# A change to a kernel

A Trainium2 kernel in raw Bass. Each change is traced through the code before it is run; then its result is given, and at the end why.

## The inputs

From the reference program:

~~~python
D_MODEL = 2048
BATCH = 1
SEQ = 128
DEPTH = 2
DEC_BATCH = 1
DEC_SEQ = 128
PAST_LEN = 128
GRID_W = 64
HEAD_DIM = 64
BLK = 128
A_HEADS = 8
A_KV_HEADS = 2
A_GROUP = A_HEADS // A_KV_HEADS
WIN = 128
DIFF_HEADS = 4
DIFF_V_DIM = 2 * HEAD_DIM
NA_HEADS = 8
NA_ROWS = 8
NA_COLS = 16
F_GROUPS = 4
F_GROUP_W = 128
N_BRANCH = 4
BR_W = A_HEADS * HEAD_DIM
IN_W = A_HEADS * HEAD_DIM + 2 * A_KV_HEADS * HEAD_DIM + 2 * DIFF_HEADS * 2 * HEAD_DIM + DIFF_HEADS * DIFF_V_DIM + 3 * NA_HEADS * HEAD_DIM + F_GROUPS * F_GROUP_W
N_GROUPS = 4
EXP_PER_GROUP = 4
N_EXPERTS = N_GROUPS * EXP_PER_GROUP
TOP_K = 2
D_EXPERT = 256
ROPE_BASE = 10000.0
EPS = 1e-6
NEG = -1e30
kernel_name = 'hybrid_diffusion_prefix_trunk_step'
F32 = jnp.float32
_drawn_inputs = setup_inputs
def setup_inputs(seed: int = 0) -> dict:
    key = jax.random.key(seed)
    ks = iter(jax.random.split(key, 40))
    def nrm(shape, scale=1.0):
        return jax.random.normal(next(ks), shape, F32) * scale
    D = D_MODEL
    return {
        'x_prompt': nrm((BATCH, SEQ, D)),
        'x_sample': nrm((DEC_BATCH, DEC_SEQ, D)),
        'cache_attn_k': nrm((DEC_BATCH, DEPTH, PAST_LEN, A_KV_HEADS, HEAD_DIM)),
        'cache_attn_v': nrm((DEC_BATCH, DEPTH, PAST_LEN, A_KV_HEADS, HEAD_DIM)),
        'cache_diff_k': nrm((DEC_BATCH, DEPTH, PAST_LEN, DIFF_HEADS, 2, HEAD_DIM)),
        'cache_diff_v': nrm((DEC_BATCH, DEPTH, PAST_LEN, DIFF_HEADS, DIFF_V_DIM)),
        'cache_na_k': nrm((DEC_BATCH, DEPTH, PAST_LEN, NA_HEADS, HEAD_DIM)),
        'cache_na_v': nrm((DEC_BATCH, DEPTH, PAST_LEN, NA_HEADS, HEAD_DIM)),
        'c': nrm((DEC_BATCH, D)),
        'c_ctx': nrm((D,)),
        'w_mod': nrm((DEPTH, D, 6 * D), D ** -0.5),
        'b_mod': nrm((DEPTH, 6 * D), 0.01),
        'norm1_g': 1.0 + nrm((DEPTH, D), 0.05),
        'w_in': nrm((DEPTH, D, IN_W), D ** -0.5),
        'attn_sink': nrm((DEPTH, A_HEADS)),
        'diff_lambda': nrm((DEPTH, 4, HEAD_DIM), 0.1),
        'diff_sub_g': 1.0 + nrm((DEPTH, DIFF_V_DIM), 0.05),
        'na_rpb': nrm((DEPTH, NA_HEADS, 2 * NA_ROWS - 1, 2 * NA_COLS - 1), 0.1),
        'w_branch': nrm((DEPTH, N_BRANCH, BR_W, D), BR_W ** -0.5),
        'w_gate': nrm((DEPTH, D, N_BRANCH * D), D ** -0.5),
        'b_gate': nrm((DEPTH, N_BRANCH * D), 0.01),
        'w_out': nrm((DEPTH, D, D), D ** -0.5),
        'norm2_g': 1.0 + nrm((DEPTH, D), 0.05),
        'w_router_group': nrm((DEPTH, D, N_GROUPS), D ** -0.5),
        'b_router_group': nrm((DEPTH, N_GROUPS), 0.01),
        'w_router_expert': nrm((DEPTH, D, N_EXPERTS), D ** -0.5),
        'b_router_expert': nrm((DEPTH, N_EXPERTS), 0.01),
        'w_exp_gate': nrm((DEPTH, N_EXPERTS, D, D_EXPERT), D ** -0.5),
        'w_exp_up': nrm((DEPTH, N_EXPERTS, D, D_EXPERT), D ** -0.5),
        'w_exp_down': nrm((DEPTH, N_EXPERTS, D_EXPERT, D), D_EXPERT ** -0.5),
        'final_g': 1.0 + nrm((D,), 0.05),
    }
def setup_inputs(seed=0):
    import zlib
    import numpy as np
    out = dict(_drawn_inputs(seed))
    spreads = {}
    factors = {'b_gate': 3.48,
     'b_router_group': 3.093,
     'attn_sink': 8.0,
     'na_rpb': 2.879,
     'b_router_expert': 3.01}
    for name, (base, spread) in spreads.items():
        noise = np.random.default_rng([zlib.crc32(name.encode()), seed]).standard_normal(out[name].shape)
        drawn = base * np.exp(spread * noise) if base else spread * noise
        out[name] = __import__('jax').numpy.asarray(drawn.astype(out[name].dtype))
    for name, factor in factors.items():
        out[name] = (out[name] * factor).astype(out[name].dtype)
    return out
~~~

## The kernel

This version passes the check below. Parts that the changes do not touch are left out, as marked.

~~~python
import math
from contextlib import ExitStack
import numpy as np
import concourse.bass as bass
from concourse import mybir
F32 = mybir.dt.float32
F32R = mybir.dt.float32r
U32 = mybir.dt.uint32
I32 = mybir.dt.int32
ALU = mybir.AluOpType
ACT = mybir.ActivationFunctionType
AX = mybir.AxisListType
P = 128
TILES = 2
PROMPT, SAMPLE = 0, 1
COLS = 512
KB = 4
RAW_SLOTS = 4
SPLIT_SLOTS = 2
MOD_SLOTS = 4
HALF = 2
HALVES = KB // HALF
HD = 64
EPS = 1e-6
GRID_W = 64
# ... lines 26 to 30 left out
class Cursor:
    def __init__(self):
        self.at = {}
        self.loop = None
        self.first = False
    def next(self, name):
        k = self.at.get(name, 0)
        self.at[name] = k + 1
        if self.loop is None:
            return k
        register, first, start, rates = self.loop
        return (register - first) * rates.get(name, 0) + k
    def done(self, name):
        k = self.next(name)
        self.at[name] -= 1
        return k
    def parity(self, name, slots):
        return self.at.get(name, 0) % slots
    def rounds(self, engine, count, body):
        start = dict(self.at)
        self.first = True
        body(0)
        self.first = False
# ... lines 54 to 65 left out
def shape_constants():
# ... lines 67 to 73 left out
    fourier = np.concatenate([np.cos(w), np.sin(w)], 1).astype(np.float32)
    ident = np.eye(P, dtype=np.float32)
    back = t // GRID_W * GRID_W + GRID_W - 1 - t % GRID_W
# ... lines 77 to 90 left out
    earlier = (t[:, None] < t[None, :]).astype(np.float32)
# ... lines 92 to 94 left out
    places, at = {}, 0
# ... lines 96 to 99 left out
def trunk(nc, io, places, sizes):
    D = io["x_prompt"].shape[2]
    DEPTH = io["attn_sink"].shape[0]
    NK = D // P
    NE, DE, IN_W = sizes
    NCH = D // COLS
    MODS = 6 * D // COLS
    UPC = NK // KB
    FIRST = 2 * D // COLS
    def mod_stage(l, stage):
# ... lines 110 to 120 stand in the diff
    IN_CHUNKS = IN_W // COLS
    IN_REST = IN_W - IN_CHUNKS * COLS
    GROUP_N = 4
# ... lines 124 to 129 stand in the diff
        def place(name, shape, dtype=F32, at=None):
            size = 4 * int(np.prod(shape[1:]))
            where = spot[0] if at is None else at
            t = nc.alloc_sbuf_tensor_at(name, shape, dtype, offset=where)
            if at is None:
                spot[0] += (size + 31) // 32 * 32
            return t
        raw_w = place("raw_w", [P, RAW_SLOTS, KB, COLS])
        high_w = place("high_w", [P, SPLIT_SLOTS, KB, COLS], F32R)
        low_w = place("low_w", [P, SPLIT_SLOTS, KB, COLS], F32R)
# ... lines 140 to 143 left out
        by_slot = place("by_slot", [P, NK, 2 * P], at=spot[0] - 32768)
# ... lines 145 to 147 left out
        region = spot[0]
# ... lines 149 to 155 left out
        gate_row = place("gate_row", [P, TILES, D], at=mix)
# ... lines 157 to 161 left out
        ones_at = spot[0] - 8192
# ... lines 163 to 165 left out
        full_at = spot[0] - 4096
        full = place("full", [P, 2, COLS], at=full_at)
        cache_bc = place("cache_bc", [P, 2, 512])
        unsort = place("unsort", [P, GROUP_N, TILES, P], F32R, at=spot[0] - 4096)
# ... lines 170 to 181 left out
        sinks = place("sinks", [P, DEPTH, A_H])
        small = place("small", [P, 128])
        spans = place("spans", [P, 2, NE], I32, at=spot[0] - 256)
# ... lines 185 to 191 stand in the diff
        sorted_high = place("sorted_high", [P, TILES, COLS], F32R, at=ones_at)
        sorted_low = place("sorted_low", [P, TILES, COLS], F32R, at=full_at)
# ... lines 194 to 200 stand in the diff
        sum_sq, rstd = small[:, 0:2], small[:, 2:4]
        lam_sum, lam_exp, lam = small[:, 4:6], small[:, 6:8], small[:, 8:9]
        top = small[:, 16:24]
# ... lines 204 to 212 left out
        fourier = constant("fourier")
        fold = const[:, places["fold"][0]:places["fold"][0] + 2]
        banks = [ctx.enter_context(nc.psum_tensor(f"bank{i}", [P, 512], F32)) for i in range(8)]
        turn_banks, mod_bank = banks[5:7], banks[7]
        back_banks = (turn_banks, (banks[4], mod_bank))
        def sem(name):
            return ctx.enter_context(nc.semaphore(name))
        raw_in = [sem(f"raw_in{i}") for i in range(RAW_SLOTS)]
        high_ready, unit_used = sem("high_ready"), sem("unit_used")
        low_ready = [sem(f"low_ready{i}") for i in range(RAW_SLOTS)]
        chunk_read, gate_ready = sem("chunk_read"), sem("gate_ready")
        mod_in = [sem(f"mod_in{i}") for i in range(MOD_SLOTS)]
        mod_used, mod_copied, mod_turned, mod_stored = sem("mod_used"), sem("mod_copied"), sem("mod_turned"), sem("mod_stored")
        hid_turned, hid_high_ready, hid_stored = sem("hid_turned"), sem("hid_high_ready"), sem("hid_stored")
        start_in, start_turned, cond_sig, cond_ready = sem("start_in"), sem("start_turned"), sem("cond_sig"), sem("cond_ready")
        pick_in, pick_ready, vectors_in = sem("pick_in"), sem("pick_ready"), sem("vectors_in")
        bg_in, bg_clear, bg_high, bg_ready = sem("bg_in"), sem("bg_clear"), sem("bg_high"), sem("bg_ready")
        squares, mean_ready, root_ready, normed_ready = sem("squares"), sem("mean_ready"), sem("root_ready"), sem("normed_ready")
        norm_turned, norm_full, norm_high, norm_low = sem("norm_turned"), sem("norm_full"), sem("norm_high"), sem("norm_low")
        roped = sem("roped")
        cache_a_in, cache_bc_in, hankel_in, lam_in_s, router_in = sem("cache_a_in"), sem("cache_bc_in"), sem("hankel_in"), sem("lam_in_s"), sem("router_in")
        lam_sum_ready, lam_exp_ready = sem("lam_sum_ready"), sem("lam_exp_ready")
        hankel_ready = sem("hankel_ready")
        f_first, f_copied, f_second = sem("f_first"), sem("f_copied"), sem("f_second")
        qk_turned, qk_ready = sem("qk_turned"), sem("qk_ready")
        scored, top_ready, exp_ready, weights_ready = sem("scored"), sem("top_ready"), sem("exp_ready"), sem("weights_ready")
        p_turned, p_ready, pv_done, out_high, out_low = sem("p_turned"), sem("p_ready"), sem("pv_done"), sem("out_high"), sem("out_low")
        sub_squares, sub_mean, sub_root, sub_ready, sub_turned = sem("sub_squares"), sem("sub_mean"), sem("sub_root"), sem("sub_ready"), sem("sub_turned")
        diag_ready, row_summed, row_ready = sem("diag_ready"), sem("row_summed"), sem("row_ready")
        merged_turned, merged_high, merged_low = sem("merged_turned"), sem("merged_high"), sem("merged_low")
        routed, route_top, route_exp, comb_ready = sem("routed"), sem("route_top"), sem("route_exp"), sem("comb_ready")
        gate_diag_ready = sem("gate_diag_ready")
        final_in, final_scaled, out_stored, cache_stored = sem("final_in"), sem("final_scaled"), sem("out_stored"), sem("cache_stored")
# ... lines 246 to 254 stand in the diff
            return [(b, t) for b in "ABC" for t in (SAMPLE, PROMPT)]
        def q_blocks(b):
            return 4
# ... lines 258 to 278 left out
        def unit(name, i):
# ... lines 280 to 282 left out
        def _(sp):
            at = Cursor()
            def load(src, width=COLS):
                slot = at.parity("unit", RAW_SLOTS)
                at.next("unit")
                need(sp, low_ready[slot], at.next(f"in{slot}") * HALVES)
                sp.dma_start(raw_w[:, slot, :, 0:width], src).then_inc(raw_in[slot], 16)
            def load_mod(l, c):
                for j in range(UPC):
                    slot = at.parity("mod_unit", MOD_SLOTS)
                    need(sp, mod_used, at.next("mod_unit") - MOD_SLOTS + 1)
                    sp.dma_start(mod_w[:, slot, :, :], unit("w_mod", (c + l * MODS) * UPC + j)).then_inc(mod_in[slot], 16)
            def load_mods(chunks):
                need(sp, unit_used, (at.done("unit") - UPC) * HALVES if chunks else 0)
                for l, c in chunks:
                    load_mod(l, c)
# ... lines 299 to 320 left out
            for l in range(DEPTH):
                def operands():
# ... lines 323 to 330 left out
                    for qr in range(2):
                        for kr in range(2):
                            first = (l * C_H * (2 * NA_ROWS - 1) + NA_ROWS - 1 - qr + kr) * PAD_W
                            src = bass.AP(tensor=rpb.tensor, offset=first,
# ... lines 335 to 376 left out
                def merge():
# ... lines 378 to 381 left out
                def w_out(n):
                    for j in range(UPC):
                        load(unit("w_out", (n + l * NCH) * UPC + j))
                    if at.first:
                        merge()
# ... lines 387 to 393 stand in the diff
                            slot = at.parity("unit", RAW_SLOTS)
                            at.next("unit")
                            need(sp, low_ready[slot], at.next(f"in{slot}") * HALVES)
                            sp.dma_start(raw_w[:, slot, :, :], unit("w_exp_gate_up", (i * 2 + h + l * NE) * UPC + j)).then_inc(raw_in[slot], 16)
# ... lines 398 to 412 left out
        def _(act):
            at = Cursor()
            def split_high(width=COLS):
                slot, part = at.parity("unit", RAW_SLOTS), at.parity("unit", SPLIT_SLOTS)
                u = at.next("unit")
                k = at.next(f"in{slot}")
                act.wait_ge(raw_in[slot], k * 16 + 16)
                for h in range(HALVES):
# ... lines 421 to 426 stand in the diff
            def root_mean_square():
                for t in range(TILES):
                    act.activation(normed[:, t, :], x[:, t, :], ACT.Square, accum_out=sum_sq[:, t:t + 1]).then_inc(squares, 1)
                    act.drain()
                act.wait_ge(mean_ready, at.next("norm") + 1)
                act.activation(rstd, rstd, ACT.Sqrt).then_inc(root_ready, 1)
            def norm():
                for i in range(2 * KB):
                    t, g = i // KB, i % KB
                    act.wait_ge(norm_full, at.next("norm_group") + 1)
                    act.activation(in_high[:, g * KB:(g + 1) * KB, t, :],
                                   full[:, i % 2, :].rearrange("p (k n) -> p k n", n=P), ACT.Copy).then_inc(norm_high, 1)
            act.wait_ge(start_turned, 1)
            act.activation(sig[:, 0, 0:2 * NK], mod_bank[:, 0:2 * NK], ACT.Sigmoid).then_inc(cond_sig, 1)
# ... lines 441 to 443 left out
            act.activation(pick[:, :, :], proj[0:36, 0, 0:4 * P].rearrange("p (b n) -> p b n", b=4), ACT.Copy).then_inc(pick_ready, 1)
            for l in range(DEPTH):
# ... lines 446 to 449 left out
                def copy_proj(col, width, after):
                    at.next("chunk")
                    act.wait_ge(unit_used, (at.done("unit") - after) * HALVES)
                    for t in range(TILES):
                        dst, src = proj[:, t, bass.ds(col, width)], banks[copy_proj.pair * 2 + t][:, 0:width]
                        if isinstance(col, int) and col == AQ:
                            dst = dst.rearrange("p (h a d) -> p a h d", a=2, d=HD)
                            src = src.rearrange("p (a h d) -> p a h d", a=2, d=HD)
# ... lines 458 to 487 left out
                for t in (SAMPLE, PROMPT):
                    n = at.next("fourier")
                    act.wait_ge(f_first, n + 1)
                    for g in range(2):
                        for part, scale in ((0, 1.0 / P), (1, -1.0 / P)):
                            src = banks[g][:, :].rearrange("p (g c n) -> p g c n", g=2, c=2)[:, :, part, :]
# ... lines 494 to 568 left out
                def gates(n):
                    for b in range(4):
                        for j in range(UPC):
                            if b == 0 and j == 2:
# ... lines 573 to 575 left out
                                act.activation(bg_split[:, :], bg_raw[:, :], ACT.Copy).then_inc(bg_high, 1)
# ... lines 577 to 582 left out
                for i in range(2 * KB):
                    t, g = i // KB, i % KB
                    act.wait_ge(merged_turned, at.next("merged") + 1)
                    act.activation(in_high[:, g * KB:(g + 1) * KB, t, :],
                                   turn_banks[i % 2][:, :].rearrange("p (k n) -> p k n", n=P), ACT.Copy).then_inc(merged_high, 1)
                def gate_rows():
                    for i in range(2 * KB):
                        t, g = i // KB, i % KB
                        act.wait_ge(row_summed, at.next("row") + 1)
                        act.activation(gate_row[:, t, g * COLS:(g + 1) * COLS], turn_banks[i % 2][:, :], ACT.Copy).then_inc(row_ready, 1)
# ... lines 593 to 603 left out
                def copy_back(i):
                    act.wait_ge(back_turned, at.next("back_turned") + 1)
                    act.activation(by_token[:, i % 2, i // 2 * COLS:(i // 2 + 1) * COLS], banks[i % 2][:, :], ACT.Copy).then_inc(back_copied, 1)
                for i in range(2):
                    copy_back(i)
                act.wait_ge(route_top, 2 * l + 1)
                for t in range(TILES):
# ... lines 611 to 634 stand in the diff
                                   turn_banks[hid_copy.bank][:, :], ACT.Copy).then_inc(hid_high_ready, 1)
                def window_piece(j, first):
                    at.next("window")
                    if first is not None:
                        act.wait_ge(unit_used, (at.done("unit") - UPC + 1) * HALVES)
                        ks = slice(j * KB, (j + 1) * KB)
                        act.activation(win_high[:, ks, :], by_slot[:, ks, bass.ds(first, P)], ACT.Copy).then_inc(window_high, 1)
                def experts(g):
                    first = None if at.first else act.value_load(spans[0:1, 0, bass.ds(g * PER, 1)], min_val=0, max_val=P)
                    for h in range(PER):
                        later = h or not at.first
# ... lines 646 to 652 stand in the diff
                        if later:
# ... lines 654 to 660 stand in the diff
                at.rounds(act, GROUP_N, experts)
                sigmoids((l * LAYER_CHUNKS + LAYER_CHUNKS - DOWN + 1) % 2, 0, gate_ready, DE)
                hid_copy.bank = 1
                hid_copy(NE - 1)
                first_pair = (l * LAYER_CHUNKS + LAYER_CHUNKS - DOWN) % 2
                def sorted_out(pair, after):
                    n = at.next("sorted_out")
                    act.wait_ge(unit_used, (at.done("unit") - after) * HALVES)
# ... lines 669 to 688 left out
        def _(dve):
            at = Cursor()
            def split_low(width=COLS):
                slot, part = at.parity("unit", RAW_SLOTS), at.parity("unit", SPLIT_SLOTS)
                u = at.next("unit")
                for h in range(HALVES):
                    dve.wait_ge(high_ready, u * HALVES + h + 1)
# ... lines 696 to 701 stand in the diff
                need(dve, mod_turned, m)
                dve.tensor_copy(mod_sums[:, :], mod_bank[:, :]).then_inc(mod_copied, 1)
            def mod_store(layer, c):
# ... lines 705 to 707 left out
                dve.tensor_tensor(own, own, mod_bank[:, 0:8].rearrange("p (k w) -> p k w", w=2), ALU.add).then_inc(mod_stored, 1)
            def mod_step(units):
                if at.done("mod_store") < at.done("mod_copy"):
                    mod_store(*MOD_ORDER[at.done("mod_store")])
                at.at["mod_unit"] = at.done("mod_unit") + units
                if at.done("mod_unit") // UPC > at.done("mod_copy"):
                    mod_copy()
# ... lines 715 to 721 left out
            def norm(l, which, mod_units=0):
# ... lines 723 to 728 left out
                def low(i):
# ... lines 730 to 732 left out
                    dve.tensor_tensor(in_low[:, dst, t, :], full[:, i % 2, :].rearrange("p (k n) -> p k n", n=P),
                                      in_high[:, dst, t, :].bitcast(F32), ALU.subtract).then_inc(norm_low, 1)
# ... lines 735 to 774 left out
            for l in range(DEPTH):
# ... lines 776 to 886 left out
                def merge(pair, b, n, after):
# ... lines 888 to 928 left out
                def gate_rows(first, mod_units):
                    dve.memset(ones[:, :], 1.0)
                    dve.drain()
                    for i in range(2 * KB):
                        t, g = i // KB, i % KB
                        n = at.next("row")
                        need(dve, row_summed, n - 1)
                        for k in range(KB):
                            done = dve.tensor_scalar(full[:, i % 2, k * P:(k + 1) * P], ident,
                                                     mod[:, l, first + g * KB + k, t:t + 1], None, ALU.mult)
                        done.then_inc(diag_ready, 1)
                        mod_step(mod_units)
                    mod_step(0)
# ... lines 942 to 958 left out
                dve.wait_ge(row_ready, at.done("row"))
# ... lines 960 to 964 left out
                dve.wait_ge(routed, l + 1)
# ... lines 966 to 980 left out
                dve.drain()
                groups_of = ranks[:, 0:18].rearrange("p (t n) -> p t n", t=2)
                for t in range(TILES):
# ... lines 984 to 989 stand in the diff
                dve.tensor_scalar(route[:, :, 48:64], route[:, :, 24:40], 1e30, -1e30, ALU.mult, ALU.add)
                dve.tensor_tensor(route[:, :, 24:40], route[:, :, 24:40], route[:, :, 8:24], ALU.mult)
                dve.drain()
# ... lines 993 to 995 left out
                dve.tensor_tensor(route[:, :, 43:44], picked[:, :, 1:2], picked[:, :, 0:1], ALU.subtract).then_inc(route_top, 1)
# ... lines 997 to 1033 left out
                dve.tensor_tensor(route[:, :, 47:48], route[:, :, 46:47], route[:, :, 43:44], ALU.mult)
                dve.drain()
                for t in range(TILES):
                    dve.tensor_scalar(comb[:, t, :], constant("which"), route[:, t, 44:45], route[:, t, 46:47], ALU.is_equal, ALU.mult)
# ... lines 1038 to 1060 stand in the diff
                    dve.wait_ge(gate_ready, n + 1)
                    need(dve, hid_turned, n)
                    for t in range(TILES):
                        dve.scalar_tensor_tensor(prod[:, t, 0:DE], banks[2 * pair + t][:, DE:2 * DE], comb[:, t, bass.ds(e, 1)],
# ... lines 1065 to 1069 left out
                def hid_rest(e, bank):
                    dve.wait_ge(hid_high_ready, at.next("hid") + 1)
                    cols = bass.ds(e * 512, 512)
                    dve.tensor_tensor(hid_low[:, :, :, :].rearrange("p k t n -> p (k t n)")[:, cols], turn_banks[bank][:, :],
                                      hid_high[:, :, :, :].rearrange("p k t n -> p (k t n)")[:, cols].bitcast(F32),
                                      ALU.subtract).then_inc(hid_stored, 1)
                first_pair = (l * LAYER_CHUNKS + LAYER_CHUNKS - DOWN) % 2
                def window_piece(j, first):
                    n = at.next("window")
                    if first is not None:
                        dve.wait_ge(window_high, n + 1)
                        ks = slice(j * KB, (j + 1) * KB)
                        dve.tensor_tensor(win_low[:, ks, :], by_slot[:, ks, bass.ds(first, P)], win_high[:, ks, :].bitcast(F32),
                                          ALU.subtract).then_inc(window_low, 1)
                def experts(g):
                    first = None if at.first else dve.value_load(spans[0:1, 0, bass.ds(g * PER, 1)], min_val=0, max_val=P)
                    for h in range(PER):
                        later = h or not at.first
# ... lines 1088 to 1094 stand in the diff
                                else:
                                    at.next("hidden")
                        if later:
# ... lines 1098 to 1104 stand in the diff
                hidden((first_pair + 1) % 2, NE - 1)
                hid_rest(NE - 1, 1)
                def sorted_rest(pair):
# ... lines 1108 to 1113 left out
                def add_back(n, out):
                    dve.drain()
                    dve.wait_ge(out_back, at.next("add_back") * GROUP_N + GROUP_N)
# ... lines 1117 to 1135 left out
                dve.wait_ge(row_ready, at.done("row"))
# ... lines 1137 to 1146 left out
        def _(pe):
            at = Cursor()
            def chunk(highs, lows, first_block, blocks, width=COLS, bias=None):
                pair = at.parity("chunk", 2)
                need(pe, chunk_read, at.next("chunk") - 1)
                for j in range(blocks // KB):
                    part, slot = at.parity("unit", SPLIT_SLOTS), at.parity("unit", RAW_SLOTS)
# ... lines 1154 to 1170 left out
            def mod_units(units):
                for _ in range(units):
                    slot, j = at.parity("mod_unit", MOD_SLOTS), at.parity("mod_unit", UPC)
# ... lines 1174 to 1186 left out
            def mod_step(units):
                if at.done("mod_unit") // UPC > at.done("mod_turn"):
                    mod_turn()
                mod_units(units)
            def turn(bank, col, src, width=P):
                return pe.transpose(bank[:, col:col + width], src, ident[0:src.shape[0], 0:src.shape[0]])
# ... lines 1193 to 1197 left out
            def norm(mods=0, routes=False):
# ... lines 1199 to 1215 left out
            def gate_rows(mods, diagonal, diagonal_ready):
                for i in range(2 * KB):
                    n = at.next("row")
                    pe.wait_ge(diagonal_ready, 2 * KB * l + i + 1)
                    need(pe, row_ready, n - 1)
                    pe.matmul(turn_banks[i % 2][:, :], ones[:, :], diagonal[:, i % 2, :], start=True, stop=True).then_inc(row_summed, 1)
                    mod_step(mods)
                mod_step(0)
# ... lines 1224 to 1234 left out
            for l in range(DEPTH):
# ... lines 1236 to 1243 left out
                for t in (SAMPLE, PROMPT):
# ... lines 1245 to 1253 left out
                    half = e_buf[:, t, :].rearrange("p (g c n) -> p g c n", g=4, c=2)
                    pe.matmul(banks[4][:, :], fourier[:, 0:P], half[:, :, 0, :], start=True, stop=False)
                    pe.matmul(banks[4][:, :], fourier[:, P:2 * P], half[:, :, 1, :], start=False, stop=True).then_inc(f_second, 1)
                def turn_qk(j):
                    b, t = jobs()[j]
                    row = proj[:, t, :]
# ... lines 1260 to 1282 left out
                def scores(G):
# ... lines 1284 to 1287 left out
                    for r, (q, k, half, head) in enumerate(heads(b, g)):
                        rows = slice(half * HD, (half + 1) * HD)
# ... lines 1290 to 1298 left out
                def turn_weights(G):
# ... lines 1300 to 1304 left out
                    rows = (0, 2) if b == "B" else range(4)
# ... lines 1306 to 1312 left out
                def values(G):
# ... lines 1314 to 1319 left out
                    rows = heads(b, g)
                    n = 0
                    for r in ((0, 2) if b == "B" else range(4)):
# ... lines 1323 to 1325 left out
                        for i, v in enumerate(vals):
# ... lines 1327 to 1329 left out
                            else:
                                half, slot = head % 2, (head // 4 if b == "A" else r // 2)
# ... lines 1332 to 1393 left out
                pe.matmul(banks[4][:, 64:73], earlier, groups_of[:, 0, :], start=True, stop=True)
                pe.matmul(banks[4][:, 73:82], earlier, groups_of[:, 1, :], start=True, stop=False)
                pe.matmul(banks[4][:, 73:82], ones[:, :], groups_of[:, 0, :], start=False, stop=True)
# ... lines 1397 to 1405 stand in the diff
                    need(pe, slots_low, NK // 2 * l + q - 1)
                    for k in range(2):
                        for t in range(TILES):
                            kk = 2 * q + k
# ... lines 1410 to 1436 stand in the diff
                        at.at = dict(start)
                        body(windows)
                    with pe.If(count <= P):
# ... lines 1440 to 1442 left out
                def hid_turn(bank, half):
                    n = at.next("hid")
                    pe.wait_ge(chunk_read, at.done("chunk") - half)
                    need(pe, hid_stored, n - 1)
                    for k in range(2):
                        for t in range(TILES):
                            done = turn(turn_banks[bank], (k * 2 + t) * P, prod[:, t, DE + k * P:DE + (k + 1) * P])
                    done.then_inc(hid_turned, 1)
                def expert_chunk(turned_bank, piece, windows):
                    pair = at.parity("chunk", 2)
# ... lines 1453 to 1458 stand in the diff
                        part, slot = at.parity("unit", SPLIT_SLOTS), at.parity("unit", RAW_SLOTS)
                        at.next("unit")
                        u = at.next(f"split{slot}")
                        for k in range(KB):
                            if k % HALF == 0:
                                pe.wait_ge(low_ready[slot], u * HALVES + k // HALF + 1)
# ... lines 1465 to 1474 left out
                            if k % HALF == HALF - 1:
                                done.then_inc(unit_used, 1)
                def experts(g):
                    for h in range(PER):
                        count = pe.value_load(spans[0:1, 1, bass.ds(g * PER + h, 1)], min_val=0, max_val=2 * P)
                        turned = (h + 1) % 2 if h or not at.first else None
                        if turned is None:
                            at.next("hid")
                        piece = at.next("window") * UPC + 1 if h == 0 else None
# ... lines 1484 to 1489 stand in the diff
                hid_turn(1, 0)
                pe.wait_ge(hid_stored, at.done("hid"))
                def down_units(pair, g, windows):
                    for unit in (2 * g, 2 * g + 1):
                        part, slot = at.parity("unit", SPLIT_SLOTS), at.parity("unit", RAW_SLOTS)
                        at.next("unit")
                        u = at.next(f"split{slot}")
                        for k in range(KB):
                            if k % HALF == 0:
                                pe.wait_ge(low_ready[slot], u * HALVES + k // HALF + 1)
# ... lines 1500 to 1506 left out
                            if k % HALF == HALF - 1:
                                done.then_inc(unit_used, 1)
                def back_products(out, g, windows):
                    order = windows if g == 0 else windows[::-1]
                    for t in range(TILES):
                        for n, z in enumerate(order):
                            rows = unsort_rest[:, t, :] if z else unsort[:, g, t, :]
# ... lines 1514 to 1517 left out
                def back(out, g, sorted_chunks):
# ... lines 1519 to 1522 left out
                def down_pair(i):
                    for h in range(2):
                        for g in range(GROUP_N):
# ... lines 1526 to 1528 left out
                            if g or h or not at.first:
                                back(back_banks[h if g else (h + 1) % 2], (g - 1) % GROUP_N, at.done("chunk") - 1)
                at.rounds(pe, NCH // 2, down_pair)
                back(back_banks[1], GROUP_N - 1, at.done("chunk"))
# ... lines 1533 to 1539 stand in the diff
                    need(pool, row_summed, 2 * KB * (2 * l + 1) + i - 1 if i > 1 else 0)
                    for k in range(KB):
                        done = pool.tensor_scalar(diag[:, i % 2, k * P:(k + 1) * P], ident,
                                                  mod[:, l, 80 + g * KB + k, t:t + 1], None, ALU.mult)
                    done.then_inc(gate_diag_ready, 1)
def kernel(**inputs):
# ... lines 1546 to 1554 left out
    def units(name, w):
# ... lines 1556 to 1583 left out
~~~

## The check

Each version is built for the chip and then run in the instruction-level simulator with its race detector on. The run must end, and the outputs must be finite and agree with the reference within bounds. A version can fail by a data race, a semaphore race, a deadlock, NaN or inf, wrong values, a read of memory that it has not written, or a refusal by the build. The simulator fills memory that was never written with NaN and refuses most reads of bytes that still belong to an earlier tile.

## Change 1, to the kernel above

~~~diff
--- before.py
+++ after.py
@@ -110,11 +110,11 @@
         spans = {"fourier": [(l, FIRST, FIRST + 2)], "attention": [(l, FIRST + 2, MODS - 2)]}
         if l + 1 < DEPTH:
             spans |= {"merge": [(l, MODS - 2, MODS)], "mixer rows": [(l + 1, 0, 2)], "norm": [(l + 1, 2, FIRST - 4)],
-                      "expert rows": [(l + 1, FIRST - 4, FIRST - 2)], "sort": [(l + 1, FIRST - 2, FIRST)]}
+                      "turn back": [(l + 1, FIRST - 4, FIRST)]}
         else:
             spans |= {"norm": [(l, MODS - 2, MODS)]}
         return [(m, c) for m, a, b in spans.get(stage, []) for c in range(a, b)]
-    STAGES = ("fourier", "attention", "merge", "mixer rows", "norm", "expert rows", "sort")
+    STAGES = ("fourier", "attention", "merge", "mixer rows", "norm", "turn back")
     MOD_ORDER = [(0, c) for c in range(FIRST)] + [m for l in range(DEPTH) for s in STAGES for m in mod_stage(l, s)]
     A_H, B_H, C_H = 8, 4, 8
     AQ, AK, AV, BQ, BK, BV, CQ, CK, CV, FF = 0, 512, 640, 768, 1280, 1792, 2304, 2816, 3328, 3840
@@ -124,6 +124,7 @@
     PER = NE // GROUP_N
     DOWN = GROUP_N * NCH
     LAYER_CHUNKS = IN_CHUNKS + 1 + 2 * 4 * NCH + NCH + NE + DOWN
+    EARLY = range(3, 3 + SPLIT_SLOTS * HALVES)
     LAM = [0.8 - 0.6 * math.exp(-0.3 * l) for l in range(DEPTH)]
     with ExitStack() as ctx:
         spot = [(nc.sbuf_base + 31) // 32 * 32]
@@ -185,7 +186,7 @@
         numbers = place("numbers", [P, 3 * P], at=region)
         sort = place("sort", [P, TILES, 2 * P], at=region + 2048)
         ranks = place("ranks", [P, 256], at=region + 4096)
-        diag = place("diag", [P, 2, COLS], at=region + 8192)
+        diag = place("diag", [P, 2, COLS], at=full_at)
         sort_windows = place("sort_windows", [P, TILES, GROUP_N, P], at=region + 12288)
         by_token = place("by_token", [P, TILES, D], at=region + 16384)
         unsort_rest = place("unsort_rest", [P, TILES, P], F32R, at=region + 4 * NE * 4 * TILES * P)
@@ -194,7 +195,7 @@
         comb = place("comb", [P, TILES, 16])
         router_b = place("router_b", [P, DEPTH, 20])
         route = place("route", [P, TILES, 96], at=region + 32768 + 240 * NK)
-        ones = place("ones", [P, P], at=ones_at)
+        ones = place("ones", [P, P], at=ones_at + 4 * 256)
         picked = place("picked", [P, TILES, 8])
         picked_at = place("picked_at", [P, TILES, 8], U32)
         assert spot[0] <= nc.sbuf_usable_end, spot[0] - nc.sbuf_usable_end
@@ -246,9 +247,9 @@
         x_ready = sem("x_ready")
         numbers_in, keys_ready, keys_spread, sort_ready = sem("numbers_in"), sem("keys_ready"), sem("keys_spread"), sem("sort_ready")
         unsort_turned, unsort_ready, comb_sorted = sem("unsort_turned"), sem("unsort_ready"), sem("comb_sorted")
-        comb_taken = sem("comb_taken")
         back_turned, back_copied = sem("back_turned"), sem("back_copied")
         sort_summed, slots_high, slots_low = sem("sort_summed"), sem("slots_high"), sem("slots_low")
+        slots_kept = sem("slots_kept")
         windows_ready, window_high, window_low = sem("windows_ready"), sem("window_high"), sem("window_low")
         out_sorted_high, out_back, added = sem("out_sorted_high"), sem("out_back"), sem("added")
         def jobs():
@@ -387,7 +388,7 @@
                 at.rounds(sp, NCH, w_out)
                 def routing():
                     sp.dma_start(numbers[:, :], io["numbers"]).then_inc(numbers_in, 16)
-                    load_mods(mod_stage(l, "norm") + mod_stage(l, "expert rows") + mod_stage(l, "sort"))
+                    load_mods(mod_stage(l, "norm") + mod_stage(l, "turn back"))
                 def experts(i):
                     for h in range(2):
                         for j in range(UPC):
@@ -421,6 +422,16 @@
                     need(act, unit_used, (u - SPLIT_SLOTS) * HALVES + h + 1)
                     ks = slice(h * HALF, (h + 1) * HALF)
                     act.activation(high_w[:, part, ks, 0:width], raw_w[:, slot, ks, 0:width], ACT.Copy).then_inc(high_ready, 1)
+            def split_early(half):
+                if half == 0:
+                    act.wait_ge(raw_in[at.parity("unit", RAW_SLOTS)], at.done(f"in{at.parity('unit', RAW_SLOTS)}") * 16 + 16)
+                slot, part, u = at.parity("unit", RAW_SLOTS), at.parity("unit", SPLIT_SLOTS), at.done("unit")
+                act.wait_ge(unit_used, (u - SPLIT_SLOTS) * HALVES + half + 1)
+                ks = slice(half * HALF, (half + 1) * HALF)
+                act.activation(high_w[:, part, ks, :], raw_w[:, slot, ks, :], ACT.Copy).then_inc(high_ready, 1)
+                if half == HALVES - 1:
+                    at.next("unit")
+                    at.next(f"in{slot}")
             def mods_done():
                 act.wait_ge(mod_used, mods_done.units)
             mods_done.units = UPC * FIRST
@@ -611,24 +622,28 @@
                     done = act.activation(route[:, t, 64:68], route[:, t, 0:4], ACT.Exp, bias=route[:, t, 41:42],
                                           accum_out=route[:, t, 42:43])
                 done.then_inc(route_exp, 1)
-                for i in range(2, 4):
-                    copy_back(i)
                 act.wait_ge(route_top, 2 * l + 2)
                 act.activation(route[:, :, 43:44], route[:, :, 43:44], ACT.Exp).then_inc(route_exp, 1)
-                for i in range(4, 2 * KB):
+                for i in range(2, 2 * KB):
                     copy_back(i)
-                gate_rows()
+                mods_done.units += UPC * len(mod_stage(l, "norm") + mod_stage(l, "turn back"))
                 for q in range(NK // 2):
                     act.wait_ge(sort_summed, NK // 2 * l + q + 1)
                     src = banks[2 + q % 2][:, :].rearrange("p (k n) -> p k n", k=2)
-                    act.activation(by_slot[:, 2 * q:2 * q + 2, :], src, ACT.Copy)
                     act.activation(win_high[:, 2 * q:2 * q + 2, :], src[:, :, 0:P], ACT.Copy).then_inc(slots_high, 1)
-                act.wait_ge(unsort_turned, l + 1)
-                for h in range(2):
-                    act.activation(unsort[:, 2 * h:2 * h + 2, :, :].rearrange("p g t n -> p (g t n)"), turn_banks[h][:, :], ACT.Copy).then_inc(unsort_ready, 1)
-                act.activation(unsort_rest[:, :, :].rearrange("p t n -> p (t n)"), banks[4][:, 2 * P:(2 + TILES) * P], ACT.Copy).then_inc(unsort_ready, 1)
-                mods_done.units += UPC * len(mod_stage(l, "norm") + mod_stage(l, "expert rows") + mod_stage(l, "sort"))
-                mods_done()
+                    act.activation(by_slot[:, 2 * q:2 * q + 2, :], src, ACT.Copy).then_inc(slots_kept, 1)
+                    if q == EARLY[0]:
+                        mods_done()
+                    if q in EARLY:
+                        split_early((q - EARLY[0]) % HALVES)
+                def unsort_copies():
+                    act.wait_ge(unsort_turned, l + 1)
+                    for h in range(2):
+                        act.activation(unsort[:, 2 * h:2 * h + 2, :, :].rearrange("p g t n -> p (g t n)"), turn_banks[h][:, :], ACT.Copy).then_inc(unsort_ready, 1)
+                    act.activation(unsort_rest[:, :, :].rearrange("p t n -> p (t n)"), mod_bank[:, 0:TILES * P], ACT.Copy).then_inc(unsort_ready, 1)
+                def row_copy(i):
+                    act.wait_ge(row_summed, at.next("row") + 1)
+                    act.activation(gate_row[:, :, :].rearrange("p t n -> p (t n)")[:, bass.ds(i * COLS, COLS)], mod_bank[:, :], ACT.Copy).then_inc(row_ready, 1)
                 def hid_copy(e):
                     act.wait_ge(hid_turned, at.next("hid") + 1)
                     act.activation(hid_high[:, :, :, :].rearrange("p k t n -> p (k t n)")[:, bass.ds(e * 512, 512)],
@@ -646,7 +661,13 @@
                         for j in range(UPC):
                             if h == 0:
                                 window_piece(j, first)
+                            if at.first and h == 0 and j < SPLIT_SLOTS:
+                                at.next(f"in{at.parity('unit', RAW_SLOTS)}")
+                                at.next("unit")
+                                continue
                             split_high()
+                            if at.first and h == 1 and j == 2:
+                                unsort_copies()
                             if j == 1 and later:
                                 sigmoids((l * LAYER_CHUNKS + LAYER_CHUNKS - DOWN + h + 1) % 2, 2, gate_ready, DE)
                         hid_copy.bank = (h + 1) % 2
@@ -654,7 +675,12 @@
                             hid_copy(g * PER + (h - 1))
                         else:
                             at.next("hid")
+                        if h % 2:
+                            row_copy(g * 2 + h // 2)
                         at.next("chunk")
+                at.at["unit"] -= SPLIT_SLOTS
+                for i in range(SPLIT_SLOTS):
+                    at.at[f"in{(at.at['unit'] + i) % RAW_SLOTS}"] -= 1
                 for name, n in (("hid", 1), ("window", UPC)):
                     at.at[name] = at.at.get(name, 0) - n
                 act.wait_ge(sort_ready, l + 1)
@@ -696,6 +722,14 @@
                     ks = slice(h * HALF, (h + 1) * HALF)
                     dve.tensor_tensor(low_w[:, part, ks, 0:width], raw_w[:, slot, ks, 0:width],
                                       high_w[:, part, ks, 0:width].bitcast(F32), ALU.subtract).then_inc(low_ready[slot], 1)
+            def split_early(half):
+                slot, part, u = at.parity("unit", RAW_SLOTS), at.parity("unit", SPLIT_SLOTS), at.done("unit")
+                dve.wait_ge(high_ready, u * HALVES + half + 1)
+                ks = slice(half * HALF, (half + 1) * HALF)
+                dve.tensor_tensor(low_w[:, part, ks, :], raw_w[:, slot, ks, :], high_w[:, part, ks, :].bitcast(F32),
+                                  ALU.subtract).then_inc(low_ready[slot], 1)
+                if half == HALVES - 1:
+                    at.next("unit")
             def mod_copy():
                 m = at.next("mod_copy")
                 dve.wait_ge(mod_used, m * UPC + UPC)
@@ -984,6 +1018,7 @@
                     dve.tensor_scalar(groups_of[:, t, 0:4], constant("which")[:, 0:4], route[:, t, 40:41], None, ALU.is_equal)
                     done = dve.tensor_scalar(groups_of[:, t, 4:9], constant("which")[:, 0:5], route[:, t, 40:41], None, ALU.is_gt)
                 done.then_inc(keys_ready, 1)
+                mod_step(0)
                 for t in range(TILES):
                     dve.tensor_scalar(route[:, t, 24:40], constant("group"), route[:, t, 40:41], None, ALU.is_equal)
                 dve.drain()
@@ -1038,23 +1073,24 @@
                     dve.tensor_scalar(route[:, t, 48:64], constant("which"), route[:, t, 45:46], route[:, t, 47:48], ALU.is_equal, ALU.mult)
                 dve.drain()
                 dve.tensor_tensor(comb[:, :, :], comb[:, :, :], route[:, :, 48:64], ALU.add).then_inc(comb_ready, 1)
-                mod_step(0)
                 for t in range(TILES):
                     for g in range(GROUP_N):
                         done = dve.tensor_scalar(sort_windows[:, t, g, :], numbers[:, 0:P], in_window[:, t, g:g + 1], None, ALU.is_equal)
                 done.then_inc(windows_ready, 1)
+                at.at["row"] += 2 * KB
                 for _ in range(2 * KB):
-                    at.next("row")
-                    mod_step(len(mod_stage(l, "expert rows")) * UPC // (2 * KB))
+                    mod_step(len(mod_stage(l, "turn back")) * UPC // (2 * KB))
                 mod_step(0)
                 for q in range(NK // 2):
-                    dve.wait_ge(slots_high, NK // 2 * l + q + 1)
+                    dve.wait_ge(slots_kept, NK // 2 * l + q + 1)
                     src = banks[2 + q % 2][:, :].rearrange("p (k n) -> p k n", k=2)[:, :, 0:P]
                     dve.tensor_tensor(win_low[:, 2 * q:2 * q + 2, :], src, win_high[:, 2 * q:2 * q + 2, :].bitcast(F32), ALU.subtract).then_inc(slots_low, 1)
-                    mod_step(len(mod_stage(l, "sort")) * UPC // (NK // 2))
-                dve.wait_ge(comb_sorted, l + 1)
-                dve.tensor_copy(comb[:, :, :].rearrange("p t e -> p (t e)"), banks[4][:, 0:TILES * NE]).then_inc(comb_taken, 1)
-                mod_step(0)
+                    if q in EARLY:
+                        split_early((q - EARLY[0]) % HALVES)
+                def comb_copy():
+                    dve.wait_ge(comb_sorted, l + 1)
+                    dve.tensor_copy(comb[:, :, :].rearrange("p t e -> p (t e)"), banks[4][:, 0:TILES * NE])
+                    dve.drain()
                 def hidden(pair, e):
                     n = at.next("hidden")
                     dve.drain()
@@ -1088,7 +1124,12 @@
                         for j in range(UPC):
                             if h == 0:
                                 window_piece(j, first)
-                            split_low()
+                            if at.first and h == 0 and j < SPLIT_SLOTS:
+                                at.next("unit")
+                            else:
+                                split_low()
+                            if at.first and h == 1 and j == 1:
+                                comb_copy()
                             if j == 1:
                                 if later:
                                     hidden((first_pair + h + 1) % 2, g * PER + (h - 1))
@@ -1098,7 +1139,7 @@
                             hid_rest(g * PER + (h - 1), (h + 1) % 2)
                         else:
                             at.next("hid")
-                for name, n in (("hidden", 1), ("hid", 1), ("window", UPC)):
+                for name, n in (("hidden", 1), ("hid", 1), ("window", UPC), ("unit", SPLIT_SLOTS)):
                     at.at[name] = at.at.get(name, 0) - n
                 dve.drain()
                 at.rounds(dve, GROUP_N, experts)
@@ -1397,9 +1438,13 @@
                 for t in range(TILES):
                     done = pe.matmul(banks[4][:, 82:91], ones[:, :], groups_of[:, t, :], start=t == 0, stop=t == 1)
                 done.then_inc(keys_spread, 1)
+                mods = len(mod_stage(l, "turn back")) * UPC // (2 * KB)
+                mod_step(mods)
+                mod_step(mods)
                 for i in range(2, 2 * KB):
                     turn_back(i)
-                gate_rows(len(mod_stage(l, "expert rows")) * UPC // (2 * KB), diag, gate_diag_ready)
+                    mod_step(mods)
+                mod_step(0)
                 pe.wait_ge(sort_ready, l + 1)
                 pe.wait_ge(back_copied, 2 * KB * (l + 1))
                 for q in range(NK // 2):
@@ -1410,27 +1455,28 @@
                             done = pe.matmul(banks[2 + q % 2][:, k * 2 * P:(k + 1) * 2 * P], by_token[:, t, kk * P:(kk + 1) * P], sort[:, t, :],
                                              start=t == 0, stop=t == 1)
                     done.then_inc(sort_summed, 1)
-                    mod_step(len(mod_stage(l, "sort")) * UPC // (NK // 2))
-                mod_step(0)
-                pe.wait_ge(comb_ready, l + 1)
-                pe.wait_ge(windows_ready, l + 1)
-                for g in range(GROUP_N):
-                    for t in range(TILES):
-                        pe.matmul(banks[4][:, g * PER:(g + 1) * PER], sort_windows[:, t, g, :], comb[:, t, g * PER:(g + 1) * PER], start=t == 0, stop=t == 1)
-                for t in range(TILES):
-                    done = pe.matmul(banks[4][:, NE:2 * NE], sort[:, t, P:2 * P], comb[:, t, :], start=t == 0, stop=t == 1)
-                done.then_inc(comb_sorted, 1)
-                pe.wait_ge(row_ready, at.done("row"))
-                for g in range(GROUP_N):
-                    for t in range(TILES):
-                        turn(turn_banks[g // 2], (g % 2 * TILES + t) * P, sort_windows[:, t, g, :])
-                pe.wait_ge(comb_taken, l + 1)
-                for t in range(TILES):
-                    done = turn(banks[4], 2 * P + t * P, sort[:, t, P:2 * P])
-                done.then_inc(unsort_turned, 1)
                 counts = [pe.value_load(spans[0:1, 1, g * PER:g * PER + 1], min_val=0, max_val=2 * P) for g in range(GROUP_N)]
                 pe.wait_ge(slots_low, NK // 2 * (l + 1))
-                pe.wait_ge(unsort_ready, 3 * (l + 1))
+                def sort_outputs():
+                    pe.wait_ge(comb_ready, l + 1)
+                    pe.wait_ge(windows_ready, l + 1)
+                    for g in range(GROUP_N):
+                        for t in range(TILES):
+                            pe.matmul(banks[4][:, g * PER:(g + 1) * PER], sort_windows[:, t, g, :], comb[:, t, g * PER:(g + 1) * PER], start=t == 0, stop=t == 1)
+                    for t in range(TILES):
+                        done = pe.matmul(banks[4][:, NE:2 * NE], sort[:, t, P:2 * P], comb[:, t, :], start=t == 0, stop=t == 1)
+                    done.then_inc(comb_sorted, 1)
+                    for g in range(GROUP_N):
+                        for t in range(TILES):
+                            turn(turn_banks[g // 2], (g % 2 * TILES + t) * P, sort_windows[:, t, g, :])
+                    for t in range(TILES):
+                        done = turn(mod_bank, t * P, sort[:, t, P:2 * P])
+                    done.then_inc(unsort_turned, 1)
+                def row_step(half):
+                    n = at.next("row")
+                    pe.wait_ge(gate_diag_ready, at.next("diag") + 1)
+                    pe.wait_ge(row_ready, n)
+                    pe.matmul(mod_bank[:, :], ones[:, :], diag[:, half, :], start=True, stop=True).then_inc(row_summed, 1)
                 def of_windows(count, body):
                     start = dict(at.at)
                     def own(*windows):
@@ -1453,6 +1499,8 @@
                     need(pe, chunk_read, at.next("chunk") - 1)
                     for j in range(UPC):
                         if j == 3 and turned_bank is not None:
+                            if at.first:
+                                pe.wait_ge(unsort_ready, 3 * (l + 1))
                             hid_turn(turned_bank, 1)
                         if piece is not None:
                             pe.wait_ge(window_low, piece + j)
@@ -1484,6 +1532,10 @@
                         if at.first:
                             piece = None
                         of_windows(count, lambda windows: expert_chunk(turned, piece, windows))
+                        if at.first and h == 0:
+                            sort_outputs()
+                        if h % 2:
+                            row_step(h // 2)
                 for name in ("hid", "window"):
                     at.at[name] = at.at.get(name, 0) - 1
                 at.rounds(pe, GROUP_N, experts)
@@ -1533,7 +1585,7 @@
         @block.gpsimd
         def _(pool):
             for l in range(DEPTH):
-                pool.wait_ge(normed_ready, TILES * (2 * l + 1) + 1)
+                pool.wait_ge(routed, l + 1)
                 pool.wait_ge(mod_stored, MOD_ORDER.index((l, MODS - 1)) + 1)
                 for i in range(2 * KB):
                     t, g = i // KB, i % KB
~~~

### Trace

1. Hunks in order.
   - `mod_stage`/`STAGES`: "expert rows" and "sort" become "turn back", still chunks FIRST-4..FIRST.
   - `EARLY = range(3, 7)`.
   - `diag` moves to `full_at`; `ones` moves to `ones_at + 1024`.
   - `comb_taken` is dropped, `slots_kept` added.
   - SP: one `load_mods` list.
   - Act: `split_early`; `copy_back` reordered; `gate_rows()` dropped; sort loop split over `slots_high`/`slots_kept`; `unsort_copies`; `row_copy` from `mod_bank`; cursor rollback.
   - DVE: `split_early`, an extra `mod_step(0)`, `comb_copy`, rollback of `unit`.
   - PE: mod steps moved among `turn_back`; `sort_outputs`, `row_step`, a wait on `unsort_ready`.
   - Pool: waits `routed` instead of `normed_ready`.

2. Mod schedule. NCH=4, NK=16, UPC=4, FIRST=8, MODS=24. "turn back" in layer 0 is (1,4)..(1,7), 4 chunks, 16 units. PE: `mods` = 16//8 = 2; two steps, six in the loop, then `mod_step(0)`: 16 units, and the last call turns the last chunk. DVE: eight steps of 16//8 = 2, then 0. With c chunks done before: step 2 copies c+1, step 3 stores it, step 8 copies c+4, the zero step stores it. Layer 1 has 0 chunks. Counts agree.

3. Can the early PE mod steps deadlock with DVE? PE reaches them after `keys_spread`, which needs `keys_ready`, given before DVE's new `mod_step(0)`. That call copies or stores at most the pending norm chunk. If it must store, the turn it awaits comes in PE's `mod_step(0)` right after `norm`, past nothing DVE still owes. If PE's next units need that store, this call gives it; the copy that PE's next turn awaits comes in DVE's later mod steps, after `comb_ready`. That path needs `route_exp`, and Act now issues both exps before `copy_back(2)`. Act's waits there are on `route_top` from DVE only. No cycle.

4. Sort loop. Act at q: wait `sort_summed`, copy `win_high`, copy `by_slot` with `slots_kept`. DVE waits `slots_kept` 8l+q+1, so both Act reads of bank 2+q%2 precede DVE's read; ScalarE is strict FIFO, so the later increment also covers `win_high`. PE rewrites the bank at q only with `slots_low` 8l+q-1, i.e. after q-2 was subtracted. Two banks, no overlap. `slots_high` no longer has a printed waiter, which harms nothing.

5. Early splits. q=3,4 are halves 0,1 of unit U; q=5,6 those of U+1. Could `high_w` still be needed by mod weights? `mods_done()` runs at q=3 before the first split, with `mods_done.units` raised by norm plus turn back. PE finished those units before its sort products. The `unit_used` wait (U-2)*2+half+1 concerns `w_out` units already issued. DVE waits `high_ready` U*2+half+1, and `low_ready[slot]` rises by 1 per half, as PE counts.

6. Cursors. Act: `unit` falls by 2, and `in` for slots U%4 and (U+1)%4 by 1; the first trip's h=0, j=0,1 advances both again and skips the split. DVE rolls back `unit` by 2 and does likewise. Each group then takes 16 units, a multiple of 4 and of 2, and 4 per slot. Later trips keep slots and values.

7. Group 0 interleave. PE: chunk h=0 (units 0-3), `sort_outputs`, then chunk h=1. DVE: split unit 5 needs unit 3 used; then `comb_copy` waits `comb_sorted`, sent before unit 4 is touched. Act: sigmoids at j=1, split unit 6 (needs unit 4 used), then `unsort_copies`. PE at h=1, j=3 waits `unsort_ready` 3(l+1), which follows Act's unit-6 split; unit 4 is already used by then. DVE's `hidden(…, 0)` follows `comb_copy` and its drain. No cycle, and `comb` is replaced only after its last matmul read.

8. Banks in `sort_outputs`. Bank 4's key and rank readers precede `comb_ready`. `mod_bank`'s last `mod_store` precedes DVE's sort loop, and `pe.wait_ge(slots_low, NK // 2 * (l + 1))` orders that. The turn banks get hidden transposes only after the `unsort_ready` wait, which covers bank 5, bank 6 and `mod_bank`.

9. Rows. `row_step` runs at h=1 and h=3: i = 2g + h//2 and half = i%2, matching Pool's `i % 2`. PE's first n is 8(2l+1), already reached by `row_ready`; next it needs one more, given by the previous `row_copy`. Pool at i=2 needs `row_summed` 8(2l+1)+1, the first row product: the half is free. `gate_row` flattened at i*512 equals t*2048+g*512. Act blocks on `row_summed` after splitting units 4-7, so PE can finish chunk h=1 and answer. At i=7 the counts reach 16(l+1), and DVE's `at.at["row"] += 2 * KB` agrees.

10. Is the last `row_copy` ordered before PE reuses `mod_bank` as a back bank? Before the down stage PE waits `hid_stored` for the last expert; that needs `hid_copy(NE - 1)`, which Act issues after `row_copy(7)`. Ordered. The same wait covers bank 4's `comb_copy`.

11. Moved bytes. Pool writes `diag` over `full` only after `routed`, when PE's row products in the mixer's `gate_rows`, the last readers of `full`, are done. `sorted_low` takes `full_at`, and `sorted_high` covers `ones`; the Act and DVE hidden tails follow `row_summed` of i=7. In the experts `sigmoids` uses width DE=256, i.e. 1024 bytes per tile, which fits `ones` at +1024 if `sig` lies at `ones_at`. The owner of `full_at` and the homes of `sig` and `prod` are in lines left out. Whether `prod` shares bytes with `diag` cannot be read; no printed line shows an overlap.

12. Region reuse. Expert 0's hidden tile starts `hid_high`, and expert 1's could reach `sort` at +2048. Both are written after `hid_turned`, and PE issues those turns after `sort_outputs`, the last reader of `sort` and `sort_windows`. `spans` is loaded on PE after the q=7 wait on `slots_low`, which follows DVE's writes in order.

13. Operands. Pool touches SBUF only; `mod_bank` takes 512 fp32 columns at most, one bank. Pool's `mod` read is guarded by `mod_stored`; its last value, 48, is reached in the DVE mod steps before any `row_step`.

14. Weighing. No printed line gives a fault. The riskiest new access is the row product and `unsort_rest` sharing `mod_bank`, closed by `pe.wait_ge(unsort_ready, 3 * (l + 1))` and `pe.wait_ge(row_ready, n)`. The residual risk is an unseen overlay under `diag`. The forecast is a pass.

Verdict before the run: it passes the check (chance of passing: 76 in 100).

### Result

The version passed the check. It also gave the right result on a Trainium2 chip.

## Why change 1 passed

A near version failed with a data race:

~~~text
PsumBankConflict: PSUM bank conflict (core 0): PE WRITE(bank2) and the earlier DVE READ(bank2) both use PSUM bank 2, partitions 0-31, and nothing orders them: the earlier instruction is DVE instruction #708 and engine PE is only synchronized with DVE instructions through #707.
Prior Instruction I-6787 : DVE TensorCopy wait:S[comb_sorted]>=1 out=[dt.float32@comb_102_set:[[32, 128], [1, 32]]] in=[dt.float32@bank2_set:[[512, 128], [1, 32]]]  update:S[comb_taken]++1
[cut]
~~~

From that version to this one (the hunks that bear on the fault; 4 others are left out):

~~~diff
--- before.py
+++ after.py
@@ -248,5 +248,4 @@
         numbers_in, keys_ready, keys_spread, sort_ready = sem("numbers_in"), sem("keys_ready"), sem("keys_spread"), sem("sort_ready")
         unsort_turned, unsort_ready, comb_sorted = sem("unsort_turned"), sem("unsort_ready"), sem("comb_sorted")
-        comb_taken = sem("comb_taken")
         back_turned, back_copied = sem("back_turned"), sem("back_copied")
         sort_summed, slots_high, slots_low = sem("sort_summed"), sem("slots_high"), sem("slots_low")
@@ -1091,5 +1090,6 @@
                 def comb_copy():
                     dve.wait_ge(comb_sorted, l + 1)
-                    dve.tensor_copy(comb[:, :, :].rearrange("p t e -> p (t e)"), banks[2][:, 0:TILES * NE]).then_inc(comb_taken, 1)
+                    dve.tensor_copy(comb[:, :, :].rearrange("p t e -> p (t e)"), banks[4][:, 0:TILES * NE])
+                    dve.drain()
                 def hidden(pair, e):
                     n = at.next("hidden")
@@ -1129,5 +1129,5 @@
                             else:
                                 split_low()
-                            if at.first and h == 0 and j == 1:
+                            if at.first and h == 1 and j == 1:
                                 comb_copy()
                             if j == 1:
@@ -1456,21 +1456,21 @@
                                              start=t == 0, stop=t == 1)
                     done.then_inc(sort_summed, 1)
-                pe.wait_ge(comb_ready, l + 1)
-                pe.wait_ge(windows_ready, l + 1)
-                pe.wait_ge(slots_low, NK // 2 * (l + 1) - 1)
-                for g in range(GROUP_N):
-                    for t in range(TILES):
-                        pe.matmul(banks[2][:, g * PER:(g + 1) * PER], sort_windows[:, t, g, :], comb[:, t, g * PER:(g + 1) * PER], start=t == 0, stop=t == 1)
-                for t in range(TILES):
-                    done = pe.matmul(banks[2][:, NE:2 * NE], sort[:, t, P:2 * P], comb[:, t, :], start=t == 0, stop=t == 1)
-                done.then_inc(comb_sorted, 1)
-                for g in range(GROUP_N):
-                    for t in range(TILES):
-                        turn(turn_banks[g // 2], (g % 2 * TILES + t) * P, sort_windows[:, t, g, :])
-                for t in range(TILES):
-                    done = turn(banks[4], 2 * P + t * P, sort[:, t, P:2 * P])
-                done.then_inc(unsort_turned, 1)
                 counts = [pe.value_load(spans[0:1, 1, g * PER:g * PER + 1], min_val=0, max_val=2 * P) for g in range(GROUP_N)]
                 pe.wait_ge(slots_low, NK // 2 * (l + 1))
+                def sort_outputs():
+                    pe.wait_ge(comb_ready, l + 1)
+                    pe.wait_ge(windows_ready, l + 1)
+                    for g in range(GROUP_N):
+                        for t in range(TILES):
+                            pe.matmul(banks[4][:, g * PER:(g + 1) * PER], sort_windows[:, t, g, :], comb[:, t, g * PER:(g + 1) * PER], start=t == 0, stop=t == 1)
+                    for t in range(TILES):
+                        done = pe.matmul(banks[4][:, NE:2 * NE], sort[:, t, P:2 * P], comb[:, t, :], start=t == 0, stop=t == 1)
+                    done.then_inc(comb_sorted, 1)
+                    for g in range(GROUP_N):
+                        for t in range(TILES):
+                            turn(turn_banks[g // 2], (g % 2 * TILES + t) * P, sort_windows[:, t, g, :])
+                    for t in range(TILES):
+                        done = turn(mod_bank, t * P, sort[:, t, P:2 * P])
+                    done.then_inc(unsort_turned, 1)
                 def row_step(half):
                     n = at.next("row")
@@ -1532,6 +1534,5 @@
                         of_windows(count, lambda windows: expert_chunk(turned, piece, windows))
                         if at.first and h == 0:
-                            pe.wait_ge(comb_taken, l + 1)
-                            pe.wait_ge(unsort_ready, 3 * (l + 1))
+                            sort_outputs()
                         if h % 2:
                             row_step(h // 2)
~~~

The product of `comb` is the fragile place: DVE must read it before PE writes that bank again. The version uses `banks[4]`, which is outside the expert chunks' pairs in banks 0 to 3. Its next printed writer is a back product, behind `pe.wait_ge(hid_stored, at.done("hid"))`. DVE gives those increments after `comb_copy()` in its in-order queue. The rule comes from the PSUM skill page: two engines on one bank and quadrant need an order, whatever the columns.

The near version put the product in `banks[2]` and placed `pe.wait_ge(comb_taken, l + 1)` after expert 0's chunk. The code gives 77 chunks a layer, and 45 precede layer 0's experts, so expert 0 takes pair 1, banks 2 and 3. The message names this DVE read (`comb_sorted`>=1, `bank2_set`, `comb_taken`) against a PE write of bank 2, with PE synchronized only through DVE #707. The PE instruction is cut; likely it is expert 0's first matmul. In layer 1 the index is 122, pair 0, so expert 0 misses bank 2 (not run).

The new turns of `unsort_rest` and the row products share `mod_bank`; `pe.wait_ge(unsort_ready, 3 * (l + 1))` and `pe.wait_ge(row_ready, n)` separate them.

The trace in hindsight. The forecast was right. Steps 7, 8 and 10 decided it: the interleave closes without a cycle, `unsort_ready` precedes any reuse of banks 5, 6 and `mod_bank`, and the `hid_stored` wait also covers the DVE read of bank 4. The trace did not compute the chunk parity (45 is odd) that makes bank 2 unsafe in layer 0; bank 4 lies outside both pairs and is safe from the expert chunks at either parity. Step 11 rested on left-out lines for the homes of `sig` and `prod` and the owner of `full_at`, and step 12 on the unprinted placement of `hid_high`. The pass settles the doubt about an overlay under `diag` for the checker, and the right result on the chip agrees for that run.

To carry over. When a PSUM result is moved in among double-buffered chunk products, compute from the chunk count which bank pair the next chunk takes in each layer, and check that the wait for the reader stands before that chunk's first matmul, or that the result lies in a bank outside the pairs.
